# A change to a kernel

A Trainium2 kernel in Tile. Each change is traced through the code before it is run; then its result is given, and at the end why.

## The inputs

From the reference program:

~~~python
D_MODEL = 1024
BATCH = 1
SEQ = 512
DEPTH = 1
CHUNK = 128
A_GROUPS = 8
A_WIDTH = 1024
A_GROUP_DIM = A_WIDTH // A_GROUPS
N_HEADS = 8
N_KV_HEADS = 2
HEAD_DIM = 128
IDX_HEADS = 8
IDX_DIM = 64
TOPK_MAX = 256
Q_BLOCK = 128
ROPE_THETA = 500000.0
ROT_DIM = HEAD_DIM // 4
IDX_ROT_DIM = IDX_DIM // 4
D_FF = -(-8 * D_MODEL // (3 * 256)) * 256
EPS = 1e-6
NEG_INF = -1e30
IN_SIZES = (A_WIDTH, A_WIDTH, N_HEADS * HEAD_DIM, N_KV_HEADS * HEAD_DIM,
            N_KV_HEADS * HEAD_DIM, IDX_HEADS * IDX_DIM, IDX_DIM, IDX_HEADS,
            D_MODEL, D_MODEL)
IN_COLS = sum(IN_SIZES)
kernel_name = "hybrid_gated_gmlp_dsa_block"
_drawn_inputs = setup_inputs
def setup_inputs(seed: int = 0) -> dict:
    key = jax.random.key(seed)
    ks = jax.random.split(key, 24)
    f32 = jnp.float32
    nrm = lambda k_, shape, scale: jax.random.normal(k_, shape, f32) * scale
    d = D_MODEL
    x = jax.random.normal(ks[0], (BATCH, SEQ, d), f32)
    c = jax.random.normal(ks[1], (BATCH, d), f32)
    offset = jax.random.randint(ks[2], (BATCH, 1), 0, 1024, dtype=jnp.int32)
    positions = offset + jnp.arange(SEQ, dtype=jnp.int32)[None, :]
    return {
        "x": x,
        "c": c,
        "positions": positions,
        "w_ada": nrm(ks[3], (DEPTH, d, 6 * d), 0.5 * d ** -0.5),
        "b_ada": nrm(ks[4], (DEPTH, 6 * d), 0.02),
        "norm1_g": 1.0 + nrm(ks[5], (DEPTH, d), 0.02),
        "w_in": nrm(ks[6], (DEPTH, d, IN_COLS), d ** -0.5),
        "gmlp_ln_g": 1.0 + nrm(ks[7], (DEPTH, A_WIDTH), 0.02),
        "gmlp_ln_b": nrm(ks[8], (DEPTH, A_WIDTH), 0.02),
        "gmlp_w_s": nrm(ks[9], (DEPTH, A_GROUPS, CHUNK, CHUNK), 0.5 * CHUNK ** -0.5),
        "gmlp_b_s": 1.0 + nrm(ks[10], (DEPTH, A_GROUPS, CHUNK), 0.02),
        "idx_k_ln_g": 1.0 + nrm(ks[11], (DEPTH, IDX_DIM), 0.02),
        "idx_k_ln_b": nrm(ks[12], (DEPTH, IDX_DIM), 0.02),
        "w_proj_a": nrm(ks[13], (DEPTH, A_WIDTH, d), A_WIDTH ** -0.5),
        "w_proj_b": nrm(ks[14], (DEPTH, N_HEADS * HEAD_DIM, d), (N_HEADS * HEAD_DIM) ** -0.5),
        "w_out": nrm(ks[15], (DEPTH, d, d), d ** -0.5),
        "norm2_g": 1.0 + nrm(ks[16], (DEPTH, d), 0.02),
        "w_ffn_in": nrm(ks[17], (DEPTH, d, 2 * D_FF), d ** -0.5),
        "w_ffn_out": nrm(ks[18], (DEPTH, D_FF, d), D_FF ** -0.5),
        "final_norm_g": 1.0 + nrm(ks[19], (d,), 0.02),
    }
def setup_inputs(seed=0):
    import zlib
    import numpy as np
    out = dict(_drawn_inputs(seed))
    spreads = {}
    factors = {'b_ada': 2.858,
     'norm1_g': 8.0,
     'gmlp_ln_g': 8.0,
     'gmlp_ln_b': 8.0,
     'gmlp_b_s': 8.0,
     'idx_k_ln_g': 8.0,
     'idx_k_ln_b': 8.0,
     'norm2_g': 8.0,
     'final_norm_g': 2.837}
    for name, (base, spread) in spreads.items():
        noise = np.random.default_rng([zlib.crc32(name.encode()), seed]).standard_normal(out[name].shape)
        drawn = base * np.exp(spread * noise) if base else spread * noise
        out[name] = __import__('jax').numpy.asarray(drawn.astype(out[name].dtype))
    for name, factor in factors.items():
        out[name] = (out[name] * factor).astype(out[name].dtype)
    return out
~~~

## The kernel

This version passes the check below. Parts that the changes do not touch are left out, as marked.

~~~python
import math
from collections import deque
from contextlib import ExitStack
import concourse.bass as bass
import concourse.tile as tile
from concourse import mybir
from concourse._compat import with_exitstack
F32 = mybir.dt.float32
F32R = mybir.dt.float32r
I32 = mybir.dt.int32
AF = mybir.ActivationFunctionType
OP = mybir.AluOpType
AX = mybir.AxisListType
S = 512
D = 1024
# ... lines 16 to 23 left out
def block_kernel(ctx: ExitStack, tc: tile.TileContext, x, positions, w_ada, b_ada, w_in,
# ... lines 25 to 27 left out
    T, V, A, P, SY = nc.tensor, nc.vector, nc.scalar, nc.gpsimd, nc.sync
    ctx.enter_context(tc.manual_schedule())
    base = ctx.enter_context(tc.tile_pool(name="base", bufs=1))
    psum = ctx.enter_context(tc.tile_pool(name="psum", bufs=1, space=bass.MemoryType.PSUM))
    x, out = x[0], out[0]
    w_ada, w_in, w_ffn_in, w_ffn_out = w_ada[0], w_in[0], w_ffn_in[0], w_ffn_out[0]
    w_pa, w_pb, w_o = w_proj_a[0], w_proj_b[0], w_out[0]
    def bank(k, name="bank"):
        return psum.tile([128, 512], F32, name=name, tag=f"b{k}", bufs=1)
    def f(ap):
        return ap.bitcast(F32)
    def rows_bcast(vec, n):
        return bass.AP(tensor=vec.tensor, offset=vec.offset, ap=[[0, 128], [1, n]])
    def mm3(o, wl, rl, start, stop, **kw):
        (wh, wlo), (rh, rlo) = wl, rl
        T.matmul(o, wh, rh, start=start, stop=False, **kw)
        T.matmul(o, wh, rlo, start=False, stop=False, **kw)
        T.matmul(o, wlo, rh, start=False, stop=stop, **kw)
    stream, wseq, chunk = [], [], {}
    st = dict(prep=0, limit=1 << 30)
    RAWB = 3
    mrot = [0]
    def add_w(src, kts, c0, n, lo=None, where=None):
        stream.append(dict(kind="w", src=src, kts=kts, c0=c0, n=n, lo=lo or V, where=where))
        wseq.append(len(stream) - 1)
        return len(stream) - 1
    def add_m(dma, fn, early=False, mid=True):
        stream.append(dict(kind="m", fn=fn, dma=dma, early=early, mid=mid and not early))
        return len(stream) - 1
    def issue(i):
        e = stream[i]
        if e["kind"] == "m" and e["early"]:
            k = mrot[0]
            mrot[0] += 1
            raw = s2pair(k % 8, F32).rearrange("p a n -> p (a n)")
        elif e["kind"] == "m" and e["mid"]:
            raw = mid.tile([128, 1024], F32, name="mraw", tag="A2", bufs=1)
        else:
            raw = base.tile([128, 1024], F32, name="raw", tag="raw", bufs=RAWB)
        e["raw"] = raw
        if e["kind"] == "m":
            e["dma"](raw)
            return
        k0, nk, n = e["kts"][0], len(e["kts"]), e["n"]
        src = e["src"][k0 * 128:(k0 + nk) * 128, :]
        e["view"] = lambda t: t[:, :nk * n].rearrange("p (j n) -> p j n", j=nk)
        v = e["view"](raw)
        o = 0
        for c0, cn in (e["c0"] if isinstance(e["c0"], tuple) else ((e["c0"], n),)):
            SY.dma_start(v[:, :, o:o + cn], src[:, c0:c0 + cn].rearrange("(j p) n -> p j n", p=128))
            o += cn
    def prep(i):
        e = stream[i]
        if e["kind"] == "m":
            e["fn"](e["raw"])
            return
        m = len(e["kts"]) * e["n"]
        if e["where"] is None:
            hi = base.tile([128, 1024], F32R, name="hi", tag="hi", bufs=3)
            lo = base.tile([128, 1024], F32R, name="lo", tag="lo", bufs=3)
        else:
            t = ffn[0].tile([128, 2, 1024], F32R, name="wx", tag=e["where"], bufs=1)
            hi, lo = t[:, 0], t[:, 1]
        if i == W1[0]:
            V.tensor_copy(hi[:, :m], e["raw"][:, :m])
        else:
            A.activation(hi[:, :m], e["raw"][:, :m], AF.Copy)
        if e["lo"] == "later":
            e["do"] = lambda: V.tensor_sub(lo[:, :m], e["raw"][:, :m], f(hi[:, :m]))
        else:
            e["lo"].tensor_sub(lo[:, :m], e["raw"][:, :m], f(hi[:, :m]))
        chunk[i] = (e["view"](hi), e["view"](lo))
    def ensure(upto):
        upto = min(upto, len(stream) - 1, st["limit"] - 1)
        while True:
            for i in range(st["prep"], min(st["prep"] + 16, len(stream), st["limit"])):
                if "raw" in stream[i]:
                    continue
                if room(i):
                    issue(i)
                elif stream[i]["kind"] == "w" or not stream[i]["mid"]:
                    break
            if st["prep"] > upto:
                break
            prep(st["prep"])
            st["prep"] += 1
    def room(i):
        e = stream[i]
        pend = stream[st["prep"]:i]
# ... lines 117 to 120 left out
        return sum(p["kind"] == "w" or not (p["early"] or p["mid"]) for p in pend) < RAWB
    def get(i, ahead=2):
        k = wseq.index(i)
        ensure(wseq[min(k + ahead, len(wseq) - 1)])
        return chunk[i]
    cols = base.tile([128, 59], F32, name="cols")
# ... lines 127 to 132 left out
    cst = base.tile([128, 256], F32, name="cst")
    ident, triu = cst[:, 0:128], cst[:, 128:256]
    mid_stack = ExitStack()
    mid = mid_stack.enter_context(tc.tile_pool(name="mid", bufs=1))
    ffn = []
    def s2pair(k, dt=F32R, name="s2"):
        return base.tile([128, 2, S], dt, name=f"{name}{k}", tag=f"S2_{k}", bufs=1)
    wa = w_ada.rearrange("(p j) n -> p j n", j=8)
    accw = mid.tile([128, 2, 2, 256], F32, name="accw", tag="P0", bufs=1)
    UNITS = tuple((k, 1) for k in range(8))
    def mac(o, w, j, first, on_act=False):
        if first and on_act:
            A.activation(o, w, AF.Copy, scale=cs[:, j:j + 1])
        elif first:
# ... lines 147 to 149 left out
    def mod_w(u):
# ... lines 151 to 153 left out
        for j0 in range(0, 8, nj):
            def dma(raw, j0=j0):
                v = raw.rearrange("p (j s n) -> p j s n", j=nj, s=2)
                m = 2 if u == 0 and j0 else nj
                for j in range(0, nj, m):
                    for s in range(2):
                        SY.dma_start(v[:, j:j + m, s, :],
                                     wa[:, j0 + j:j0 + j + m, s * D + k0 * 128:s * D + k0 * 128 + n])
            def fn(raw, j0=j0):
                v = raw.rearrange("p (j s n) -> p j s n", j=nj, s=2)
                for j in range(nj):
                    mac(accw[:, u % 2, :, :n], v[:, j], j0 + j, j0 + j == 0, u > 1)
            yield dma, fn
    acc = {}
    def mod_sec(sec):
        for half in range(2):
            for q in range(4):
                def dma(raw, half=half, q=q):
                    v = raw.rearrange("p (j n) -> p j n", j=2)
                    SY.dma_start(v, wa[:, 2 * q:2 * q + 2, sec * D + half * 512:sec * D + (half + 1) * 512])
                def fn(raw, half=half, q=q):
                    if q == 0:
                        acc[sec, half] = base.tile([128, 512], F32, name="acc", tag="acc", bufs=2)
                    v = raw.rearrange("p (j n) -> p j n", j=2)
                    for j in range(2):
                        mac(acc[sec, half], v[:, j], 2 * q + j, q == 0 and j == 0)
                    if q == 3:
                        ah = None
                        if sec == 5:
                            return
                        if sec == 2:
                            ah = t512("ah", F32R)
                            al = base.tile([128, 512], F32R, name="al", tag="acc", bufs=2)
                            V.tensor_copy(ah, acc[sec, half])
                            V.tensor_sub(al, acc[sec, half], f(ah))
                            acc[sec, half] = al
                        sec_done.append((sec, half, tick[0] + 2, ah))
                yield dma, fn
    def group(src, c0, n=256, K=8, mods=None, pool=False, where=None, nm=1, mraw=True):
        ids = []
        for k0 in range(0, K, 4):
            ids.append(add_w(src, list(range(k0, min(K, k0 + 4))), c0, n,
                             P if pool == 2 or pool and k0 % 8 == 0 else V, where.pop(0) if where else None))
            for _ in range(nm):
# ... lines 198 to 203 left out
    for c in "00w11w22w33w44w55w66w77w":
        if c == "w":
            W1.append(add_w(w_in, [len(W1)], ((3072, 256), (3584, 512)), 768, "later"))
        else:
            W1M.append(add_m(*next(mods1[int(c)]), True))
    W_Q = [group(w_in, 2048 + 256 * g) for g in range(2)]
    W_VKI = [add_w(w_in, kts, ((3328, 256), (4096, 72)), 328) for kts in ([0, 1, 2], [3, 4, 5], [6, 7])]
    W_Q += [group(w_in, 2048 + 256 * g) for g in range(2, 4)]
    def mods_mid():
        for sec in (2, 3, 4):
            yield from mod_sec(sec)
# ... lines 215 to 217 left out
    W_GA, W_PA = [], []
    for g in range(4):
        W_GA.append(group(w_in, 4168 + 256 * g, mods=mm_, pool=2))
        W_PA.append(group(w_pa, 256 * g, mods=mm_ if g < 3 else None, pool=2))
    W_GB = [group(w_in, 5192 + 256 * g, pool=2 * (g == 1), mods=mm_ if g > 1 else None, mraw=False) for g in range(4)]
    stream[W_GB[1][0]]["lo"] = V
    W_PB = [group(w_pb, 256 * g, pool=True, mods=mm_ if g < 3 else None, mraw=False) for g in range(4)]
    W_O = []
    for n_, (h, k0) in enumerate(((0, 0), (1, 0), (0, 2), (1, 2), (0, 4), (0, 6), (1, 4), (1, 6))):
        W_O.append((h, add_w(w_o, [k0, k0 + 1], 512 * h, 512, V, (None, None, None, "E2", "E0", "E1", "E3", "E4")[n_])))
    mg = mod_sec(5)
    W_F = []
    for g in range(2):
        wh = ["E5", "E6", "E0", "E1"] if g == 0 else None
        W_F.append([group(w_ffn_in, 256 * g, where=wh)])
# ... lines 233 to 239 stand in the diff
    xt = []
    for i in range(4):
        t = base.tile([128, D], F32, name=f"x{i}", tag=f"X{i}", bufs=1)
        SY.dma_start(t, x[i * 128:(i + 1) * 128, :])
        xt.append(t)
        if i == 0:
            SY.dma_start(cst[:, 0:128], consts[:, 0:128])
            issue(W1M[0])
    issue(W1M[1])
    A.activation(cs, cs, AF.Silu)
    posi = mid.tile([128, 128], I32, name="posi", tag="A0", bufs=1)
    P.dma_start(posi, positions)
    sm = base.tile([128, 64], F32, name="sm")
    mhalf = base.tile([128, 8], F32, name="mhalf")
    ones = mid.tile([128, 128], F32, name="ones", tag="A3", bufs=1)
    onesr = base.tile([128, 128], F32R, name="onesr")
    P.memset(mhalf, -0.5)
    P.memset(ones, 1.0)
    V.tensor_copy(onesr, ones)
    def t512(name, dt=F32):
        return base.tile([128, 512], dt, name=name, tag="t512", bufs=3)
    def rstd(dst, src, n, scale):
        P.tensor_scalar(dst, src, scale, EPS, op0=OP.mult, op1=OP.add)
        P.tensor_tensor(dst, dst, mhalf[:, :n], op=OP.pow)
    def split(hi, lo, src):
        A.activation(hi, src, AF.Copy)
        V.tensor_sub(lo, src, f(hi))
# ... lines 267 to 269 left out
    ch = chain.append
# ... lines 271 to 286 left out
    tab = {"i": mid.tile([128, 2, S], F32, name="tab_i", tag="G2", bufs=1),
           "q": mid.tile([128, 2, S], F32, name="tab_q", tag="G3", bufs=1)}
    P.memset(tab["i"][:, 0], 1.0)
    P.memset(tab["i"][:, 1], 0.0)
# ... lines 291 to 294 left out
    def table_dma(b):
        o = slice(b * 128, (b + 1) * 128)
        for h in range(2):
            P.dma_start(tab["q"][h * 16:(h + 1) * 16, :, o], sn[b * 32:b * 32 + 16, 2 * h:2 * h + 2, :])
            for q in range(2):
                P.dma_start(tab["i"][q * 64 + h * 8:q * 64 + h * 8 + 8, :, o],
                            sn[b * 32:b * 32 + 16:2, 2 * h:2 * h + 2, :])
    def run_chain(n):
        for _ in range(n):
            if chain:
                chain.pop(0)()
    junk = mid.tile([128, D], F32, name="junk", tag="P1", bufs=1)
    ss1 = sm[:, 0:4]
    for b_ in (bsc1, bsc2):
        V.tensor_scalar(b_, b_, 1.0, None, op0=OP.add)
    V.tensor_mul(bsc1, bsc1, n1c)
    Gc = base.tile([128, 2, 16], F32, name="Gc")
    gate_b = {1: base.tile([128, D], F32, name="gate1b", tag="gate", bufs=1)}
    def sec_tasks(flush=False):
        tick[0] += 1
        while sec_done:
            sec, half, t, ah = sec_done[0]
            if t >= tick[0] and not flush:
                break
            sec_done.pop(0)
            a = acc[sec, half]
            p = bank(mbank[0], "mod")
            if sec in (2, 5):
                T.matmul(p, onesr, ah, start=True, stop=False)
                T.matmul(p, onesr, a, start=False, stop=True)
                d = gate_b[1 if sec == 2 else 2][:, half * 512:(half + 1) * 512]
                V.tensor_add(d, d, p)
                continue
            for k in range(4):
                T.transpose(p[:, k * 128:(k + 1) * 128], a[:, k * 128:(k + 1) * 128], ident)
            o = slice(half * 4, half * 4 + 4)
            if sec == 3:
                d = Gc[:, 1, 8 + half * 4:12 + half * 4]
                V.tensor_reduce(d, p.rearrange("p (k n) -> p k n", k=4), op=OP.add, axis=AX.X)
                V.tensor_add(d, d, bsh2[:, o])
            else:
                d = Gc[:, 1, half * 4:half * 4 + 4]
                V.tensor_reduce(d, p.rearrange("p (k n) -> p k n", k=4), op=OP.add, axis=AX.X)
                V.tensor_add(d, d, bsc2[:, o])
                V.tensor_mul(d, d, n2c[:, o])
    mbank = [7]
    hT = [(base.tile([128, S], F32R, name=f"h{kt}", tag=f"S1_{kt}", bufs=1),
           base.tile([128, S], F32R, name=f"hl{kt}", tag=f"S1_{8 + kt}", bufs=1)) for kt in range(8)]
    hfs = {}
    G1 = base.tile([128, 2, 8], F32, name="G1")
    def unit_of(kt):
        return next((u for u, (k0, _) in enumerate(UNITS) if k0 == kt), None)
    def stage_M(kt):
# ... lines 348 to 351 left out
        pm = bank(7, "modS")
# ... lines 353 to 357 left out
    def stage_T(kt):
        pt = bank(6, "xT")
# ... lines 360 to 362 left out
    def stage_G(kt, pm):
        if pm is None:
            return
        o = slice(kt, kt + 1)
        A.activation(G1[:, 0, o], pm[:, 0:1], AF.Identity, bias=bsh1[:, o])
        A.activation(G1[:, 1, o], pm[:, 1:2], AF.Identity, scale=n1c[:, o], bias=bsc1[:, o])
    def stage_E(kt, pt):
        g, sh = G1[:, 1, kt:kt + 1], G1[:, 0, kt:kt + 1]
        A.activation(hT[kt][0], pt, AF.Identity, scale=g, bias=sh)
        hf = hfs[kt] = t512("hf")
        A.activation(hf, pt, AF.Identity, scale=g, bias=sh)
    warm = bank(0, "warm")
    def keep_warm(n):
        for _ in range(n):
            T.matmul(warm[:, :128], ident, ident, start=True, stop=True)
    keep_warm(33)
    def norm1(i):
        A.activation(junk, xt[i], AF.Square, accum_out=ss1[:, i:i + 1])
        rstd(ss1[:, i:i + 1], ss1[:, i:i + 1], 1, 1.0 / D)
    def scale_x(i, c0, c1):
        V.tensor_scalar(xt[i][:, c0:c1], xt[i][:, c0:c1], ss1[:, i:i + 1], None, op0=OP.mult)
    def act_scale(i, c):
        A.activation(xt[i][:, c], xt[i][:, c], AF.Copy, scale=ss1[:, i:i + 1])
    norm1(0)
    run_chain(9)
    act_scale(0, slice(0, D))
    ensure(W1M[0])
# ... lines 390 to 392 left out
    scale_x(1, 0, D)
    norm1(3)
    act_scale(2, slice(0, D))
    act_scale(3, slice(0, 256))
    ensure(W1[0])
    stage_G(0, stage_M(0))
    stream[W1[0]]["do"]()
# ... lines 400 to 402 left out
    act_scale(3, slice(256, D))
    pk = [bank(4, "k0"), bank(5, "k1")]
    pqi = [bank(i, f"qi{i}") for i in range(4)]
# ... lines 406 to 409 left out
    for kt in range(8):
        hi, lo = chunk[W1[kt]]
# ... lines 412 to 415 left out
        wl = [(hi[:, 0, m * 128:(m + 1) * 128], lo[:, 0, m * 128:(m + 1) * 128]) for m in range(6)]
        hh, hl = hT[kt]
        kw = dict(skip_group_check=True)
# ... lines 419 to 486 left out
        for tk in range(4):
            A.activation(kit[:, tk], pv[tk][:, 256:320], AF.Copy)
        for tk in range(4):
# ... lines 490 to 492 left out
        for tk in range(4):
# ... lines 494 to 496 left out
        for tk in range(4):
# ... lines 498 to 500 left out
        for tk in range(4):
# ... lines 502 to 508 left out
        for tk in range(4):
            T.transpose(kp[0][:, tk * 128:(tk + 1) * 128], kin[:, tk], ident)
    def ki_a():
        p = kp[0]
        kr.append(mid.tile([128, S], F32, name="kr", tag="A1", bufs=1))
        A.activation(kr[0], p, AF.Identity, scale=igc, bias=ibc)
# ... lines 515 to 545 left out
        P.affine_select(d, d, pattern=[[-1, 128]], compare_op=OP.is_ge, fill=fill, base=0, channel_multiplier=1)
# ... lines 547 to 565 left out
    def opt_b(ids, K, rhs, banks, evac, per_chunk=None, post=None, midway=None):
        pb = [bank(b, "pb") for b in banks]
        for i in ids:
            if per_chunk:
                per_chunk()
            hi, lo = get(i)
            kts = stream[i]["kts"]
# ... lines 573 to 586 left out
    def opt_a_mm(o, tk, hi, lo, kts, lhs, K, first=True):
        for j, kt in enumerate(kts):
            a = tuple(t[:, tk * 128:(tk + 1) * 128] for t in lhs[kt])
            mm3(o, a, (hi[:, j], lo[:, j]), kt == 0 and first, kt == K - 1, skip_group_check=True)
# ... lines 591 to 630 left out
    def vki():
        pv.extend(bank(b, f"pv{i}") for i, b in enumerate((4, 5, 2, 3)))
        for ci, i in enumerate(W_VKI):
            q_tasks()
            hi, lo = get(i)
            kts = stream[i]["kts"]
# ... lines 637 to 676 left out
    for _ in range(16):
# ... lines 678 to 680 left out
        bg.append((0.5, lambda i=i: topk_end(i)))
# ... lines 682 to 684 left out
    for g in range(4):
        pb = [bank2(b, "pav") for b in nbanks()]
        for i in W_AV[g]:
# ... lines 688 to 697 left out
            hi, lo = get(i)
# ... lines 699 to 764 left out
    AS = {}
# ... lines 766 to 835 left out
    def at_T(u):
        i, hp = aun[u]
        pt, _ = AS["p", u]
        th = mid.tile([128, 4, 2, 128], F32R, name="th", tag="A2", bufs=1)
# ... lines 840 to 853 left out
    def at_pv(u):
        i, hp = aun[u]
        th, tl = AS["t", u]
        g = hp // 2
        p = bank(6, "pv")
        for s in range(i + 1):
            mm3(p[:, :256], (v_hi[:, s, g * 128:(g + 1) * 128], v_lo[:, s, g * 128:(g + 1) * 128]),
                (th[:, s].rearrange("p e n -> p (e n)"), tl[:, s].rearrange("p e n -> p (e n)")),
                s == 0, s == i)
        o = slice(i * 128, (i + 1) * 128)
# ... lines 864 to 867 left out
    def gb_part(n, ahead=2):
        for k in range(gbn[0], min(gbn[0] + n, 32)):
            g, kt = divmod(k, 8)
            i = W_GB[g][kt // 4]
            hi, lo = get(i, ahead)
            if k % 2 == 0:
                mbank[0] = (7, 1, 0, 7)[g]
                sec_tasks()
            if kt == 0:
                gbp[g] = [bank(b, "pgb") for b in ((0, 1), (7, 0), (1, 7), (0, 1))[g]]
            for m in range(2):
                cc = slice(m * 128, (m + 1) * 128)
                mm3(gbp[g][m], (hi[:, kt % 4, cc], lo[:, kt % 4, cc]), hT[kt], kt == 0, kt == 7)
            if kt == 7:
                for m in range(2):
                    A.activation(gbt[g][:, m], gbp[g][m], AF.Copy)
# ... lines 884 to 887 left out
    for s in range(NU + 3):
        if s >= 3:
            yh, yl, pp = at_pv(s - 3)
            A.activation(yh, pp, AF.Copy)
# ... lines 892 to 898 left out
        if 2 <= s <= NU + 1:
            for o, ol, p in at_T(s - 2):
                A.activation(o, p, AF.Copy)
# ... lines 902 to 909 left out
    mbank[0] = 6
    for g in range(4):
        A.activation(gbt[g], gbt[g], AF.Sigmoid)
    for i in range(4):
        xt[i] = base.tile([128, D], F32, name=f"xr{i}", tag=f"X{i}", bufs=1)
        P.dma_start(xt[i], x[i * 128:(i + 1) * 128, :])
    mT = []
    for m in range(8):
        mT.append((base.tile([128, S], F32R, name=f"mh{m}", tag=f"S1_{m}", bufs=1),
                   base.tile([128, S], F32R, name=f"ml{m}", tag=f"S1_{8 + m}", bufs=1)))
    def pb_evac(g):
        def ev(pb):
            ts = {}
            for m in range(2):
                k = 2 * g + m
                t = ts[m] = t512("mg")
                V.tensor_mul(t, pb[m], gbt[g][:, m])
                V.tensor_add(t, t, part[k // 4][:, k % 4])
                A.activation(mT[k][0], t, AF.Copy)
            for m in range(2):
                k = 2 * g + m
                V.tensor_sub(mT[k][1], ts[m], f(mT[k][0]))
# ... lines 932 to 934 left out
    sec_tasks(True)
    mid_stack.close()
    ffn.append(ctx.enter_context(tc.tile_pool(name="ffn", bufs=1)))
    ss2 = base.tile([128, 4, 5], F32, name="ss2")
# ... lines 939 to 941 left out
    def resid(p, c0, n, slot, tk, gate):
        cs_ = slice(c0, c0 + n)
        t = t512("rt")
# ... lines 945 to 947 left out
    def row_rstd(tk):
        V.tensor_reduce(r2[:, tk:tk + 1], ss2[:, tk], op=OP.add, axis=AX.X)
        P.tensor_tensor(r2[:, tk:tk + 1], r2[:, tk:tk + 1], mhalf[:, :1], op=OP.pow)
    HB = {}
    for kh in range(2):
        for th in range(2):
            HB[kh, th] = [base.tile([128, 4, 256], F32R, name="h2", tag=f"S2_{(kh * 2 + th) * 2 + e}", bufs=1)
# ... lines 955 to 957 left out
    def norm2_x(half):
        t = ffn[0].tile([128, 2, D], F32, name="xn", tag="E7", bufs=1)
        for tk in (2 * half, 2 * half + 1):
            xn[tk] = t[:, tk % 2]
            if tk % 2:
                A.activation(xn[tk], xt[tk], AF.Copy, scale=r2[:, tk:tk + 1])
            else:
                V.tensor_scalar(xn[tk], xt[tk], r2[:, tk:tk + 1], None, op0=OP.mult)
    def norm2_T(half, kts):
        if half == 0:
            for kh in range(2):
                t = ffn[0].tile([128, 4, 256], F32, name="h2f", tag=f"F{kh}", bufs=1)
                for j in range(4):
                    h2f[kh * 4 + j, 0] = t[:, j]
                h2f["t", kh, 0] = [t[:, 0:2], t[:, 2:4]]
        else:
            for kh in range(2):
                h2f["t", kh, 1] = []
                for q in range(2):
                    t = base.tile([128, 2, 256], F32, name="h2f", tag=f"S1_{kh * 2 + q}", bufs=1)
                    h2f["t", kh, 1].append(t)
                    for j in range(2):
                        h2f[kh * 4 + q * 2 + j, 1] = t[:, j]
        for k2 in kts:
            p = bank(4 + k2, "x2T")
# ... lines 983 to 987 left out
            for k in range(2):
                kt = k2 * 2 + k
                g, s = Gc[:, 1, kt:kt + 1], Gc[:, 1, 8 + kt:9 + kt]
                src = p[:, k * 256:(k + 1) * 256]
                hi, lo = (t[:, kt % 4] for t in HB[kt // 4, half])
                A.activation(hi, src, AF.Identity, scale=g, bias=s)
                hf = h2f[kt, half]
                if kt % 4 == 3:
                    A.activation(hf, src, AF.Identity, scale=g, bias=s)
                else:
                    V.tensor_scalar(hf, src, g, s, op0=OP.mult, op1=OP.add)
                V.tensor_sub(lo, hf, f(hi))
    wch = {}
    WF0 = W_F[0][0] + W_F[0][1]
    OORD = (W_O, [W_O[n_] for n_ in (0, 2, 4, 5, 1, 3, 6, 7)])
    for half in range(2):
        po = {}
        for n_, (h, i) in enumerate(OORD[half]):
            if half == 0:
                wch[i] = get(i, min(4, 7 - n_))
            hi, lo = wch[i]
            kts = stream[i]["kts"]
            if kts[0] == 0:
                po[h] = [bank(4 - 4 * half + 2 * h + e, "po") for e in range(2)]
            for e in range(2):
                opt_a_mm(po[h][e], 2 * half + e, hi, lo, kts, mT, 8)
            if kts[0] == 6:
                for e in range(2):
                    resid(po[h][e], 512 * h, 512, h, 2 * half + e, gate_b[1])
            if half == 1:
                if n_ == 1:
                    for e in range(2):
                        row_rstd(e)
                    norm2_x(0)
                if n_ == 2:
                    norm2_T(0, range(4))
                if n_ in (3, 4, 5):
                    ensure(WF0[n_ - 3])
    for e in range(2, 4):
        row_rstd(e)
    norm2_x(1)
# ... lines 1029 to 1035 stand in the diff
                gq[m] = base.tile([128, S], F32, name="gq", tag=f"S1_{m + 8 if m < 8 else m - 8}", bufs=1)
            else:
                n = 4 if m < 20 else 2
# ... lines 1039 to 1044 stand in the diff
        def ev(pb):
            for m in range(2):
                fs[m] = t512("fs")
                A.activation(fs[m], pb[m], AF.Silu)
        return ev
    def fu_evac(g):
        def ev(pb):
            for m in range(2):
                V.tensor_mul(gtile(2 * g + m), fs[m], pb[m])
        return ev
    EV = (f_evac, fu_evac)
    TB = {}
    def t_diff():
        for q in range(2):
            b11, b21, b12, b22 = (h2f["t", kh, th][q] for th in range(2) for kh in range(2))
# ... lines 1060 to 1063 left out
    def t_split(n):
        kh, th = ((0, 0), (1, 1), (0, 1), (1, 0))[n - 1]
        t = ffn[0].tile([128, 2, 4, 256], F32R, name="tb", tag=("E2", "E4", "E3", "E7")[n - 1], bufs=1)
        for q in range(2):
            split(t[:, 0, 2 * q:2 * q + 2], t[:, 1, 2 * q:2 * q + 2], h2f["t", kh, th][q])
        TB[n] = (t[:, 0], t[:, 1])
    NQ = 18
    sraw, sw = {}, {}
    def s_issue(q):
        if q >= NQ:
# ... lines 1074 to 1076 left out
        for kh in range(2):
            if q % 2 and kh:
                t = ffn[0].tile([128, 4, 2, 128], F32, name="raw", tag="F0", bufs=1)
            else:
                t = base.tile([128, 4, 2, 128], F32, name="raw", tag="raw", bufs=RAWB)
            SY.dma_start(t.rearrange("p j a n -> p j (a n)"),
                         w_ffn_in[kh * 512:(kh + 1) * 512, c0:c0 + 256].rearrange("(j p) n -> p j n", p=128))
            sraw[q].append(t)
    def s_pair(q, n):
        if q % 2 == 0:
            return (base.tile([128, 4, 2, 128], F32R, name="hi", tag="hi", bufs=3),
                    base.tile([128, 4, 2, 128], F32R, name="lo", tag="lo", bufs=3))
        if n < 2:
            t = ffn[0].tile([128, 2, 4, 2, 128], F32R, name="sx", tag=f"E{n}", bufs=1)
            return t[:, 0], t[:, 1]
# ... lines 1092 to 1099 stand in the diff
        def a0():
            d["A"] = tuple(base.tile([128, 4, 128], F32R, name="sa", tag=f"S1_{4 + 2 * (q % 2) + e}", bufs=1)
                           for e in range(2))
            A.activation(d["A"][0], A11, AF.Copy)
        def d0():
            V.tensor_add(A21, A21, A22)
            V.tensor_sub(d["A"][1], A11, f(d["A"][0]))
            V.tensor_sub(A11, A21, A11)
        def a1():
            d["B"] = s_pair(q, 0)
            A.activation(d["B"][0], rb, AF.Copy)
        def d1():
            V.tensor_sub(d["B"][1], rb, f(d["B"][0]))
            V.tensor_sub(rb, rb, A11[:, :, None, :].to_broadcast([128, 4, 2, 128]))
        def a2():
            d["C"] = s_pair(q, 1)
            A.activation(d["C"][0], ra, AF.Copy)
        def d2():
            V.tensor_sub(d["C"][1], ra, f(d["C"][0]))
        def a3():
            d["D"] = s_pair(q, 2)
            A.activation(d["D"][0], rb, AF.Copy)
        def d3():
            V.tensor_sub(d["D"][1], rb, f(d["D"][0]))
        return [(a0, d0), (a1, d1), (a2, d2), (a3, d3)]
    mgl = list(mg)
    mgr = []
    def last_mod(k):
        if k % 2 == 0:
            t = ffn[0].tile([128, 2, 1024], F32, name="mraw", tag="E6", bufs=1)
            mgr[:] = [t[:, 0], t[:, 1]]
# ... lines 1131 to 1147 stand in the diff
            return [base.tile([128, S], F32R, name="gs", tag=t, bufs=1) for t in h]
        if h[0] == "S":
            t = base.tile([128, 2, S], F32R, name="gs", tag=h, bufs=1)
        else:
            t = ffn[0].tile([128, 4, S], F32R, name="gs", tag=h, bufs=1)
# ... lines 1153 to 1163 stand in the diff
        for w in range(2):
            for ci, i in enumerate(W_F[0][w]):
                hi, lo = chunk[i]
                for j, kt in enumerate(stream[i]["kts"]):
                    for m in range(2):
                        cc = slice(m * 128, (m + 1) * 128)
                        mm3(pf[w][m][:, o], (hi[:, j, cc], lo[:, j, cc]), tuple(t[:, j] for t in HB[ci, half]),
                            kt + half == 0, kt == 7, skip_group_check=True)
                if half == 0 and w == 1 and ci == 0:
                    norm2_T(1, range(4))
            if half == 0 and w == 1:
                t_diff()
                ensure(W_F[1][0][0])
            if half == 1:
                EV[w](0)(pf[w])
                ensure(W_F[1][0][1])
                if w == 0:
                    t_split(1)
                    s_issue(-1)
# ... lines 1183 to 1189 stand in the diff
        for j in range(4):
            for m in range(2):
                cc = slice(m * 128, (m + 1) * 128)
                for th in range(2):
                    mm3(pb[m][:, th * 256:(th + 1) * 256], (hi[:, j, cc], lo[:, j, cc]),
                        tuple(t[:, j] for t in HB[ci, th]), ci + j + th == 0, ci == 1 and j == 3,
                        skip_group_check=True)
        if ci == 0:
            s_issue(0)
            pre = s_prep(-1)
        for a_, d_ in pre[2 * ci:2 * ci + 2]:
            a_()
            d_()
            if d_ is pre[2][1]:
                t_split(3)
    f_evac(1)(pb)
    def sprod(o, wb, hb, start):
        (wh, wl), (bh, bl) = wb, hb
        for j in range(4):
            mm3(o, (wh[:, j], wl[:, j]), (bh[:, j], bl[:, j]), start and j == 0, j == 3, skip_group_check=True)
    left = []
    for q in range(-1, NQ):
        g, u = 2 + q // 2, q % 2
        d = sw[q]
        s_issue(q + 2)
        pre = s_prep(q + 1)
        half_of = lambda t, e: tuple(v[:, :, e] for v in t)
        S2_, S1_, A12, A22, S4_, S3_ = (half_of(d[k], e) for k in "CBD" for e in range(2))
# ... lines 1218 to 1225 stand in the diff
        else:
            fs[0], fs[1] = t512("fs"), t512("fs")
            dst = fs
        cur = dict(fs)
        def out_direct(m, p, u=u, dst=dict(enumerate([dst[0], dst[1]])), cur=cur):
            if u:
                V.tensor_mul(dst[m][:, t0], cur[m][:, t0], p)
            else:
                A.activation(dst[m][:, t0], p, AF.Silu)
        def out_late(m, u=u, dst=dict(enumerate([dst[0], dst[1]])), cur=cur):
            if u:
                V.tensor_mul(dst[m][:, t1], dst[m][:, t1], cur[m][:, t1])
            else:
                A.activation(dst[m][:, t1], dst[m][:, t1], AF.Silu)
        pre[0][0]()
        sprod(R[0], d["A"], HB[0, 0], True)
        A.activation(R[1], R[0], AF.Copy)
# ... lines 1243 to 1248 stand in the diff
        pre[1][1]()
        if q < 0:
            t_split(4)
        sprod(R[1], S2_, TB[2], False)
        A.activation(R[2], R[1], AF.Copy)
        pre[2][0]()
        pre[2][1]()
        sprod(R[0], A12, HB[1, 0], False)
        if not u:
            out_direct(0, R[0])
        sprod(R[2], S3_, TB[3], False)
        A.activation(ps[1], R[2], AF.Copy)
        pre[3][0]()
        pre[3][1]()
        if u:
            out_direct(0, R[0])
        V.tensor_add(dst[1][:, t1], R[3], ps[1])
        sprod(R[1], S4_, HB[1, 1], False)
        out_late(1)
        V.tensor_add(dst[0][:, t1], R[1], ps[0])
        sprod(R[2], A22, TB[4], False)
        out_late(0)
# ... lines 1271 to 1280 stand in the diff
            for k in range(2):
                t = ffn[0].tile([128, 2, D], F32, name="xo", tag=f"E{5 + k}", bufs=1)
                xo.extend((t[:, 0], t[:, 1]))
        cs_ = slice(c0, c0 + n)
        V.tensor_mul(xo[tk][:, cs_], xt[tk][:, cs_], fng[:, cs_])
    def finish(tk):
        A.activation(xo[tk][:, 640:], xo[tk][:, 640:], AF.Copy, scale=r2[:, tk:tk + 1])
# ... lines 1288 to 1316 stand in the diff
                scale_g(0, 512, tk)
            continue
        ch = [get(i, 2 - k) for k, i in enumerate(ids[-3:])]
        for tk in range(4):
            for z in range(2) if tk == 3 else (None,):
# ... lines 1322 to 1328 stand in the diff
                    scale_g(512, 512, tk)
                    row_rstd(tk)
                    if tk < 2:
                        finish(tk)
                elif z == 0:
                    resid(o, 512, n, 1, tk, gate_b[2])
                    finish(2)
                else:
                    resid(o, 768, n, 2, tk, gate_b[2])
                    scale_g(512, n, tk)
                    row_rstd(tk)
                    scale_g(768, n, tk)
                    finish(tk)
_INS = ["x", "positions", "w_ada", "b_ada", "w_in", "gmlp_ln_g", "gmlp_ln_b", "gmlp_w_s", "gmlp_b_s",
        "w_proj_a", "w_proj_b", "w_out", "w_ffn_in", "w_ffn_out", "final_norm_g", "small", "consts"]
# ... lines 1344 to 1352 left out
def kernel(**inputs):
# ... lines 1354 to 1369 left out
    for name in _INS:
        a = _np.ascontiguousarray(given[name])
        arrays[f"in_{name}_dram"] = a
        args.append(nc.dram_tensor(f"in_{name}_dram", a.shape, _mybir.dt.from_np(a.dtype), kind="ExternalInput").ap())
    for i, (shape, dtype) in enumerate(_OUTS):
        dt = _mybir.dt.from_np(_np.dtype(dtype))
        args.append(nc.dram_tensor(f"out_{i}_dram", shape, dt, kind="ExternalOutput").ap())
# ... lines 1377 to 1379 left out
    got = tuple(r.results[0][f"out_{i}_dram"] for i in range(len(_OUTS)))
    return got[0]
~~~

## The check

Each version is built for the chip and then run in the instruction-level simulator with its race detector on. The run must end, and the outputs must be finite and agree with the reference within bounds. A version can fail by a data race, a semaphore race, a deadlock, NaN or inf, wrong values, a read of memory that it has not written, or a refusal by the build. The simulator fills memory that was never written with NaN and refuses most reads of bytes that still belong to an earlier tile. Tile gives a tile its slot at its first write; tiles of one tag take their slots in the order in which the code first writes them, while other ready work may be reordered; a deadlock over slots is found when the kernel is built.

## Change 1, to the kernel above

~~~diff
--- before.py
+++ after.py
@@ -233,7 +233,8 @@
         if g == 0:
             W_F[0].append(group(w_ffn_in, DFF, where=wh))
     st["limit"] = len(stream)
-    W_FO = [[add_w(w_ffn_out, [k, k + 1], 512 * h, 512) for k in range(0, 22, 2)] for h in range(2)]
+    KZ, KC = (list(range(12, 16)), list(range(16, 20))), list(range(12)) + [20, 21]
+    W_FO = [[add_w(w_ffn_out, KC[k:k + 2], 512 * h, 512) for k in range(0, len(KC), 2)] for h in range(2)]
     assert next(mm_, None) is None
     sec_done = []
     tick = [0]
@@ -1029,7 +1030,7 @@
     ensure(WF0[3])
     gate_b[2] = base.tile([128, D], F32, name="gate2b", tag="gate", bufs=1)
     P.dma_start(gate_b[2], rows_bcast(b_ada[0, 5 * D:6 * D], D))
-    gq = {}
+    gq, gz = {}, []
     def gtile(m):
         if m not in gq:
             if m < 12:
@@ -1039,6 +1040,7 @@
                 t = ffn[0].tile([128, n, S], F32, name="gq", tag=("E5", "E6", "F1")[(m - 12) // 4], bufs=1)
                 for e in range(n):
                     gq[m + e] = t[:, e]
+                gz.append(t)
         return gq[m]
     fs = {}
     def f_evac(g):
@@ -1092,8 +1094,7 @@
         return tuple(base.tile([128, 4, 2, 128], F32R, name="sx", tag=f"S2_{2 + e}", bufs=1) for e in range(2))
     def s_prep(q):
         if q >= NQ:
-            return [(lambda: ensure(wseq[w_out_at]), lambda: None), (lambda: None, lambda: g_split(1)),
-                    (lambda: None, lambda: g_split(3)), (lambda: ensure(wseq[w_out_at + 1]), lambda: g_split(4))]
+            return z_first()
         ra, rb = sraw[q]
         d = sw[q] = {}
         A11, A21, A12, A22 = ra[:, :, 0], ra[:, :, 1], rb[:, :, 0], rb[:, :, 1]
@@ -1131,17 +1132,19 @@
             for e in range(2):
                 mgl[k + e][0](mgr[e])
         mgl[k][1](mgr[k % 2])
-    def last_gate(half):
-        ah, al = t512("ah", F32R), t512("al", F32R)
-        split(ah, al, acc[5, half])
-        acc[5, half] = al
-        sec_done.append((5, half, 0, ah))
+    def last_gate():
+        t = ffn[0].tile([128, 4, S], F32R, name="ahl", tag="E6", bufs=1)
+        for half in range(2):
+            ah, al = t[:, 2 * half], t[:, 2 * half + 1]
+            split(ah, al, acc[5, half])
+            acc[5, half] = al
+            sec_done.append((5, half, 0, ah))
     gT = {}
-    GHOME = [("S1_4", "S1_5"), ("S1_6", "S1_7"), "S2_0", "S2_1", "E2", None, "E4", None, "E1", None, "S2_4", "S2_5",
-             "E3", None, "S2_6", "S2_7", "S2_2", "S2_3", "E7", None, "E0", None]
+    GHOME = ["E1", None, "E3", None, "E0", None, ("S1_4", "S1_5"), ("S1_6", "S1_7"), "S2_2", "S2_3", "E7", None,
+             "S2_4", "S2_5"]
     spare = []
-    def g_home(m):
-        h = GHOME[m]
+    def g_home(n):
+        h = GHOME[n]
         if h is None:
             return spare.pop()
         if isinstance(h, tuple):
@@ -1153,11 +1156,78 @@
             spare.append((t[:, 2], t[:, 3]))
         return t[:, 0], t[:, 1]
     def g_split(upto):
-        while len(gT) < min(upto, 22):
-            m = len(gT)
-            hi, lo = g_home(m)
+        while len(gT) < min(upto, len(KC)):
+            m = KC[len(gT)]
+            hi, lo = g_home(len(gT))
             split(hi, lo, gq[m])
             gT[m] = (hi, lo)
+    zr, zw, za = {}, {}, {}
+    ZW = {"T1": ("E2", "E4"), "T2": ("E1", "E3"), "T3": ("E0", "E7"), "T4": ("E2", "E4")}
+    ZA = {"A11": 0, "S1": 4, "S2": 6, "A12": 0, "S3": 4, "S4": 6, "A22": 0}
+    def z_issue(name):
+        kh, h = {"B11": (0, 0), "B12": (0, 1), "B21": (1, 0), "B22": (1, 1)}[name]
+        for c in range(2):
+            if name == "B11" or name == "B12" and c == 0:
+                t = base.tile([128, 2, S], F32, name="raw", tag="raw", bufs=RAWB)
+                ts = [t]
+            elif name == "B12":
+                ts = [ffn[0].tile([128, 2, S], F32, name="zraw", tag="F0", bufs=1)]
+            elif name == "B22":
+                ts = [base.tile([128, 2, S], F32, name="zraw", tag=f"S2_{2 + c}", bufs=1)]
+            else:
+                ts = [base.tile([128, 1, S], F32, name="zraw", tag=f"S1_{4 + 2 * c + e}", bufs=1) for e in range(2)]
+            k = KZ[kh][2 * c]
+            for t in ts:
+                n = t.shape[1]
+                SY.dma_start(t, w_ffn_out[k * 128:(k + n) * 128, h * 512:h * 512 + 512].rearrange("(j p) n -> p j n", p=128))
+                k += n
+            zr[name, c] = ts
+    def z_parts(ts, *others):
+        o = 0
+        for t in ts:
+            n = t.shape[1]
+            yield (t,) + tuple(x_[:, o:o + n] for x_ in others)
+            o += n
+    def w_hi(key, c, src):
+        if key in ZW:
+            t = ffn[0].tile([128, 2, 2, S], F32R, name="zw", tag=ZW[key][c], bufs=1)
+            zw[key, c] = (t[:, 0], t[:, 1])
+        else:
+            zw[key, c] = tuple(base.tile([128, 2, S], F32R, name=n, tag=n, bufs=3) for n in ("hi", "lo"))
+        for t, hi in z_parts(zr[src, c], zw[key, c][0]):
+            A.activation(hi, t, AF.Copy)
+    def w_lo(key, c, src):
+        for t, hi, lo in z_parts(zr[src, c], *zw[key, c]):
+            V.tensor_sub(lo, t, f(hi))
+    def w_sub(o, a, b, c):
+        (o_,), (b_,) = zr[o, c], zr[b, c]
+        for a_, ob, bb in z_parts(zr[a, c], o_, b_):
+            V.tensor_sub(ob, a_, bb)
+    def a_block(name):
+        kh, th = {"A11": (0, 0), "A21": (0, 1), "A12": (1, 0), "A22": (1, 1)}[name]
+        return gz[kh][:, :, th * 256:(th + 1) * 256]
+    AT_ = {"A11": "A11", "A12": "A12", "A22": "A22", "S1": "A21", "S4": "A21", "S2": "A11", "S3": "A11"}
+    def a_hi(key):
+        za[key] = tuple(base.tile([128, 4, 256], F32R, name="za", tag=f"S2_{ZA[key] + e}", bufs=1) for e in range(2))
+        A.activation(za[key][0], a_block(AT_[key]), AF.Copy)
+    def a_lo(key):
+        V.tensor_sub(za[key][1], a_block(AT_[key]), f(za[key][0]))
+    def a_sum(key):
+        a = {n: a_block(AT_[n]) for n in AT_}
+        if key == "S1":
+            V.tensor_add(a["S1"], a_block("A21"), a["A22"])
+        elif key == "S2":
+            V.tensor_sub(a["S2"], a["S1"], a["A11"])
+        elif key == "S4":
+            V.tensor_sub(a["S4"], a["A12"], a["S2"])
+        else:
+            V.tensor_sub(a["S3"], a["A22"], a["S2"])
+    def z_first():
+        return [(lambda: w_hi("B11", 0, "B11"), lambda: w_lo("B11", 0, "B11")),
+                (lambda: (a_hi("A11"), w_hi("B11", 1, "B11")), lambda: (a_lo("A11"), w_lo("B11", 1, "B11"))),
+                (lambda: None, lambda: (a_sum("S1"), w_sub("B11", "B12", "B11", 0))),
+                (lambda: (w_hi("T1", 0, "B11"), a_hi("S1")),
+                 lambda: (w_lo("T1", 0, "B11"), a_lo("S1"), w_sub("B11", "B12", "B11", 1)))]
     pf = [[bank(b, "pf") for b in bs] for bs in ((0, 1), (2, 3))]
     for half in range(2):
         o = slice(half * 256, (half + 1) * 256)
@@ -1183,7 +1253,6 @@
                 else:
                     t_split(2)
     pre = None
-    w_out_at = wseq.index(W_FO[0][0])
     pb = [bank(b, "pf1") for b in (5, 6)]
     for ci, i in enumerate(W_F[1][0]):
         hi, lo = get(i, 1)
@@ -1218,8 +1287,7 @@
         R = [bank(k + 4 * (q % 2 == 0), "R")[:, :256] for k in range(4)]
         ps = [ffn[0].tile([128, 256], F32, name="ps", tag="rt", bufs=2) for _ in range(2)]
         if q >= NQ - 2:
-            st["limit"] = W_FO[0][2] if q == NQ - 2 else 1 << 30
-            ensure(st["prep"] - 1)
+            z_issue(("B11", "B12")[q - NQ + 2])
         t0, t1 = slice(0, 256), slice(256, 512)
         if u:
             dst = [gtile(2 * g + m) for m in range(2)]
@@ -1243,6 +1311,8 @@
         pre[0][1]()
         while left:
             left.pop(0)()
+        if q == NQ - 1:
+            z_issue("B21")
         sprod(R[3], S1_, TB[1], True)
         A.activation(ps[0], R[3], AF.Copy)
         pre[1][0]()
@@ -1271,10 +1341,12 @@
         left.append(lambda fn=out_direct, p=R[2]: fn(1, p))
         if 1 <= q <= 8:
             last_mod(q - 1)
-    while left:
-        left.pop(0)()
-    fng = ffn[0].tile([128, D], F32, name="fng", tag="F0", bufs=1)
-    P.dma_start(fng, rows_bcast(final_norm_g, D))
+        if q == 9:
+            last_gate()
+        if q == 10:
+            mbank[0] = 3
+            sec_tasks(True)
+    z_issue("B22")
     xo = []
     def scale_g(c0, n, tk):
         if not xo:
@@ -1288,29 +1360,108 @@
         V.tensor_scalar(xo[tk][:, :640], xo[tk][:, :640], r2[:, tk:tk + 1], None, op0=OP.mult)
         for c, q in ((slice(0, 640), SY), (slice(640, 1024), A)):
             q.dma_start(out[tk * 128:(tk + 1) * 128, c], xo[tk][:, c])
+    Z, ZB = {}, ((4, 7), (5, 6), (1, 2), (0, 3))
+    def zprod(k, ka, kw, start):
+        if start:
+            Z[k] = [bank(ZB[k][e], "pfo") for e in range(2)]
+        (ah, al) = za[ka]
+        for c in range(2):
+            wh, wl = zw[kw, c]
+            for e in range(2):
+                o = slice(e * 128, (e + 1) * 128)
+                for j in range(2):
+                    mm3(Z[k][e], (ah[:, 2 * c + j, o], al[:, 2 * c + j, o]), (wh[:, j], wl[:, j]),
+                        start and c + j == 0, c + j == 2, skip_group_check=True)
+    def z_copy(dst, src):
+        Z[dst] = [bank(ZB[dst][e], "pfo") for e in range(2)]
+        for e in range(2):
+            A.activation(Z[dst][e], Z[src][e], AF.Copy)
+    def z_out(src):
+        Z["s", src] = [t512("ps") for _ in range(2)]
+        for e in range(2):
+            A.activation(Z["s", src][e], Z[src][e], AF.Copy)
+    def z_add(dst, src):
+        for e in range(2):
+            V.tensor_add(Z[dst][e], Z[dst][e], Z["s", src][e])
+    zprod(0, "A11", "B11", True)
+    w_hi("T1", 1, "B11")
+    w_lo("T1", 1, "B11")
+    while left:
+        left.pop(0)()
+    a_sum("S2")
+    z_copy(1, 0)
+    w_sub("B11", "B22", "B11", 0)
+    zprod(3, "S1", "T1", True)
+    a_hi("S2")
+    a_lo("S2")
+    w_hi("T2", 0, "B11")
+    w_lo("T2", 0, "B11")
+    w_sub("B11", "B22", "B11", 1)
+    w_hi("T2", 1, "B11")
+    w_lo("T2", 1, "B11")
+    z_out(3)
+    zprod(1, "S2", "T2", False)
+    a_hi("A12")
+    a_lo("A12")
+    for c in range(2):
+        w_hi("B21", c, "B21")
+        w_lo("B21", c, "B21")
+    for c in range(2):
+        w_sub("B12", "B22", "B12", c)
+    a_sum("S4")
+    w_hi("T3", 0, "B12")
+    z_copy(2, 1)
+    zprod(0, "A12", "B21", False)
+    w_lo("T3", 0, "B12")
+    a_sum("S3")
+    a_hi("S3")
+    a_lo("S3")
+    w_hi("T3", 1, "B12")
+    w_lo("T3", 1, "B12")
+    z_add(1, 3)
+    zprod(2, "S3", "T3", False)
+    a_hi("S4")
+    a_lo("S4")
+    for c in range(2):
+        w_hi("B22", c, "B22")
+        w_lo("B22", c, "B22")
+    for c in range(2):
+        w_sub("B11", "B21", "B11", c)
+    z_out(2)
+    zprod(1, "S4", "B22", False)
+    a_hi("A22")
+    a_lo("A22")
+    w_hi("T4", 0, "B11")
+    w_lo("T4", 0, "B11")
+    w_hi("T4", 1, "B11")
+    w_lo("T4", 1, "B11")
+    fng = ffn[0].tile([128, D], F32, name="fng", tag="F0", bufs=1)
+    P.dma_start(fng, rows_bcast(final_norm_g, D))
+    st["limit"] = 1 << 30
+    ensure(W_FO[0][0])
+    zprod(2, "A22", "T4", False)
+    g_split(2)
+    z_add(3, 2)
     for h in range(2):
-        pb = [bank(4 - 4 * h + tk, "pfo") for tk in range(4)]
-        pb.append(bank(7, "pfo") if h else None)
+        pb = [Z[h][0], Z[h][1], Z[2 + h][0], Z[2 + h][1]]
         ids = W_FO[h]
+        if h:
+            pb.append(bank(7, "pfo"))
+            A.activation(pb[4][:, :256], pb[3][:, 256:], AF.Copy)
         for n_, i in enumerate(ids[:-3] if h else ids):
             kts = stream[i]["kts"]
             if h == 0:
-                g_split(kts[-1] + 1)
+                g_split(2 * n_ + 2)
             hi, lo = get(i)
             if h == 0:
-                g_split(kts[-1] + 4)
+                g_split(2 * n_ + 4)
             for tk in range(4):
                 if h and tk == 3:
                     for z in range(2):
                         c = slice(256 * z, 256 * z + 256)
-                        opt_a_mm(pb[3 + z][:, :256], tk, hi[:, :, c], lo[:, :, c], kts, gT, 22)
+                        opt_a_mm(pb[3 + z][:, :256], tk, hi[:, :, c], lo[:, :, c], kts, gT, 22, False)
                 else:
-                    opt_a_mm(pb[tk], tk, hi, lo, kts, gT, 22)
-            if h == 0 and n_ in (3, 6):
-                last_gate(n_ // 6)
-            if h == 0 and n_ in (5, 8):
-                mbank[0] = n_ // 8
-                sec_tasks(True)
+                    opt_a_mm(pb[tk], tk, hi, lo, kts, gT, 22, False)
         if h == 0:
             for tk in range(4):
                 resid(pb[tk], 0, 512, 0, tk, gate_b[2])
@@ -1322,7 +1473,7 @@
                 c = slice(0, 512) if z is None else slice(256 * z, 256 * z + 256)
                 o = pb[tk] if z is None else pb[3 + z][:, :256]
                 for i, (hi, lo) in zip(ids[-3:], ch):
-                    opt_a_mm(o, tk, hi[:, :, c], lo[:, :, c], stream[i]["kts"], gT, 22)
+                    opt_a_mm(o, tk, hi[:, :, c], lo[:, :, c], stream[i]["kts"], gT, 22, False)
                 n = c.stop - c.start
                 if z is None:
                     resid(o, 512, 512, 1, tk, gate_b[2])
~~~

### Trace

1. Hunks, in order.
   - `KZ, KC`: k-tiles 12–19 leave `W_FO`; each half keeps 7 chunks (14 tiles).
   - `gz`: collects the E5, E6, F1 tiles of `gtile`.
   - `s_prep(NQ)` returns `z_first()`.
   - `last_gate`: one E6 tile instead of four `t512` tiles.
   - `GHOME`/`g_split`: 14 homes over E, S1, S2 tags.
   - New z helpers: tags raw, F0, S1_4–7, S2_0–7, hi, lo, E0–E4, E7.
   - `w_out_at` removed; `z_issue` calls at q=16, q=17 and after the loop.
   - `last_gate` at q=9, `sec_tasks` at q=10 on bank 3; the pop of `left` and `fng` move.
   - Z products in banks (4,7), (5,6), (1,2), (0,3); the final loops accumulate onto them.

2. Stream. `st["limit"] = len(stream)` precedes `W_FO`, so every `ensure` stops before it until `st["limit"] = 1 << 30`. `KC[k:k+2]` gives (0,1)…(10,11),(20,21), each contiguous, so `k0`, `nk` address the right rows. `opt_a_mm` stops at kt 21, still last. No printed use of `w_out_at` remains.

3. Does the E6 tile collide? `last_mod(q-1)` ends with k=7 at q=8, completing both `acc[5, half]`. `ahl` is first written at q=9 and read at q=10. `gtile(16)` comes at q=13 (g=8, u=1). `[128,4,S]` is 8 KiB, as is `mraw`. At q=10 R holds banks 4–7; bank 3 last held R[3] of q=9, whose `V.tensor_add` is already written. The q=10 `left` entry holds bank 6, not 3. The order is sound.

4. Raw and F0. q=16 owns two raws, q=17 one raw and F0; `s_issue(18)` returns. `z_issue("B11")` at q=16 reuses the raws consumed by `s_prep(16)` during q=15. `z_issue("B12")` at q=17 takes the raw and F0 that `s_prep(17)` consumed during q=16. B21 takes S1_4–7: S1_6/7 held `d["A"]` of q=17, but `sprod(R[0], d["A"], HB[0, 0], True)` is above that issue. B22 takes S2_2/3 after the loop; their D halves S4_ and S3_ are read before. All closed.

5. `z_first` inside q=17. `w_hi("B11",0)` takes an hi slot whose q=16 readers are issued. `a_hi("A11")` takes S2_0/1 after the only HB[0,0] product. A11 is in gz[0], tiles 12–15, written at q=9 and 11, but for the late R[2] parts, popped in q=10 and 12. `a_sum("S1")` needs tiles 16–19, from q=13 and 15; the late R[2] part of q=15 was popped in q=16. `a_hi("S1")` takes S2_4/5 after `sprod(R[0], A12, HB[1, 0], False)`. T1 chunk 0 takes E2 after TB[1] was read. Each B11 chunk is split before its `w_sub` overwrites it.

6. Does the algebra hold? S1=A21+A22, S2=S1−A11, S4=A12−S2, S3=A22−S2=A11−A21. T1=B12−B11, T2=B22−T1, T3=B22−B12, "T4"=B21−T2.
   - Z0=A11·B11, copied to Z1, then +A12·B21: C11.
   - Z1 +S2·T2, copied to Z2, +Z3 (S1·T1), +S4·B22: C12.
   - Z2 +S3·T3, saved, +A22·(B21−T2): C21.
   - Z3 + saved Z2: C22.
   
   These are Winograd's sums. In-place hazards: S4 overwrites S1 after S1's split; S3 overwrites S2 after S2's split and after S4 is formed. A22 is never overwritten. The pb order Z[h], Z[2+h] matches tokens tk 0,1 and 2,3.

7. Are the written-bits right where ScalarE seeds a bank? The Trainium skill's PSUM page says engine writes leave the bits alone and a non-first matmul adds only where set. Banks 5,6: the pf1 loop starts once at `ci + j + th == 0`, then th=1 sets the other 256 columns. Later even q give them R[1], R[2], never started. Banks 1,2: pf starts at `kt + half == 0`, half 1 sets the rest; odd q give R[1], R[2], never started. So all 512 columns are set. Banks 4,7 and 0,3 begin with start on full 512-column outputs. `pb[4]` in bank 7 is copied into columns 0–255, set by Z0. The seeds survive.

8. Bank ownership. Z0 takes 4,7 after q=16's R[0], R[3] readers. Z1 takes 5,6; the q=16 R[2] reader was popped in q=17. Bank 2's q=17 reader in `left` is popped before `z_copy(2, 1)`. Banks 0,3 have their readers above. `z_add` has one PSUM input and fp32 output, legal for VectorE. Bank 7 returns in h=1 after `resid` on Z[0][1].

9. Later slots.
   - hi/lo, three slots: B11 0,1; B21 0,1, the fourth reusing B11 0 after `zprod(0,"A11")`; B22 0 reuses B11 1; B22 1 reuses B21 0 after `zprod(0,"A12")`; the first W_FO reuses B21 1.
   - za: A12 on S2_0/1 after the A11 product, S3 on 4/5 after S1, S4 on 6/7 after S2, A22 on 0/1 after A12.
   - E1 was C of q=17 and E0 was B; both are read before T2 and T3 write them. E3, E7, E4 follow TB[3], TB[4], TB[2]. T4 on E2/E4 follows `zprod(3)`.
   - `fng` on F0 follows the last T3 split of B12 chunk 1.
   - W_FO raws follow the last T4 `w_lo`.
   - GHOME: E1/E3 after T2, E0/E7 after T3, S1_4–7 after the last B21 `w_sub`, S2_2/3 after B22, S2_4/5 after S3.
   - `t512`: q=16's `fs` are last read when `left` pops, above `z_out(3)`; its pair is read by `z_add(1, 3)` before `z_out(2)`.
   
   In each case the old tile's final reader stands above the new first write.

10. Shapes and bytes. B21's `[128,1,S]` is 2 KiB, like S1; `za` is 4 KiB, like S2; `zw` is 8 KiB, like tb. `w_sub` unpacks single tiles for o and b, and B21 appears only as `a`, whose tiles `z_parts` yields one by one while it slices o and b. No pool grows.

11. Queue cycles. SY's B11, B12, B21, B22 wait only on consumers written earlier, and the engines' waits point backward too. Lines 117–120 of `room` are left out; the printed return bounds pending raws at three.

12. The riskiest access is the accumulation onto ScalarE-seeded Z2 in banks 1,2; the `kt + half == 0` start followed by half 1's columns closes it. No fault was met, so the forecast is a pass, with residual risk in rounding or an unseen builder check.

Verdict before the run: it passes the check (chance of passing: 86 in 100).

### Result

The version passed the check. It also gave the right result on a Trainium2 chip.

## Why change 1 passed

A near version deadlocked:

~~~text
DeadlockException: Deadlock detected!
Tile fs_6994 (needed by I-7078, InstTensorTensor from kernel.py::1333) is waiting for a slot of tag 't512' of pool 'base' (bufs=3); all of that tag's slots are held by ah_6979, al_6980, fs_6993.
Tile raw_7239 (needed by I-7240, InstDMACopy from kernel.py::1180) is waiting for a slot of tag 'raw' (without tag= or offset=, a tile's tag is its name) of pool 'base' (bufs=3); all of that tag's slots are held by raw_6983, raw_6985, raw_7110.
If the tiles on a line above must be live at the same time, raise bufs= for their tag or give some of them another tag.
  line 1526, in kernel: with _tile.TileContext(nc) as tc:
~~~

From that version to this one:

~~~diff
--- before.py
+++ after.py
@@ -1133,9 +1133,11 @@
                 mgl[k + e][0](mgr[e])
         mgl[k][1](mgr[k % 2])
-    def last_gate(half):
-        ah, al = t512("ah", F32R), t512("al", F32R)
-        split(ah, al, acc[5, half])
-        acc[5, half] = al
-        sec_done.append((5, half, 0, ah))
+    def last_gate():
+        t = ffn[0].tile([128, 4, S], F32R, name="ahl", tag="E6", bufs=1)
+        for half in range(2):
+            ah, al = t[:, 2 * half], t[:, 2 * half + 1]
+            split(ah, al, acc[5, half])
+            acc[5, half] = al
+            sec_done.append((5, half, 0, ah))
     gT = {}
     GHOME = ["E1", None, "E3", None, "E0", None, ("S1_4", "S1_5"), ("S1_6", "S1_7"), "S2_2", "S2_3", "E7", None,
@@ -1340,7 +1342,7 @@
         if 1 <= q <= 8:
             last_mod(q - 1)
-        if q in (13, 14):
-            last_gate(q - 13)
-        if q == NQ - 2:
+        if q == 9:
+            last_gate()
+        if q == 10:
             mbank[0] = 3
             sec_tasks(True)
@@ -1359,8 +1361,8 @@
         for c, q in ((slice(0, 640), SY), (slice(640, 1024), A)):
             q.dma_start(out[tk * 128:(tk + 1) * 128, c], xo[tk][:, c])
-    Z = {}
+    Z, ZB = {}, ((4, 7), (5, 6), (1, 2), (0, 3))
     def zprod(k, ka, kw, start):
         if start:
-            Z[k] = [bank(((4, 5), (0, 1), (6, 7), (2, 3))[k][e], "pfo") for e in range(2)]
+            Z[k] = [bank(ZB[k][e], "pfo") for e in range(2)]
         (ah, al) = za[ka]
         for c in range(2):
@@ -1372,5 +1374,5 @@
                         start and c + j == 0, c + j == 2, skip_group_check=True)
     def z_copy(dst, src):
-        Z[dst] = [bank(((4, 5), (0, 1), (6, 7), (2, 3))[dst][e], "pfo") for e in range(2)]
+        Z[dst] = [bank(ZB[dst][e], "pfo") for e in range(2)]
         for e in range(2):
             A.activation(Z[dst][e], Z[src][e], AF.Copy)
@@ -1432,5 +1434,4 @@
     w_hi("T4", 0, "B11")
     w_lo("T4", 0, "B11")
-    z_add(3, 2)
     w_hi("T4", 1, "B11")
     w_lo("T4", 1, "B11")
@@ -1441,4 +1442,5 @@
     zprod(2, "A22", "T4", False)
     g_split(2)
+    z_add(3, 2)
     for h in range(2):
         pb = [Z[h][0], Z[h][1], Z[2 + h][0], Z[2 + h][1]]
~~~

The place that broke in the near version was the three-slot tag `t512`, which the loop needs for `fs` on every even q.

In the near version `last_gate(0)`, called at the end of q=13, took `ah` and `al` from that tag. Their readers, the matmuls in `sec_tasks(True)`, were issued only at `q == NQ - 2`, which is q=16. Trip q=14 then needs two `fs`. The first fills the third slot. The second's first writer is `V.tensor_add(dst[1][:, t1], R[3], ps[1])`, the InstTensorTensor I-7078. It would need `ah` or `al` freed by matmuls that stand two trips later in the code. The message names exactly these holders: ah_6979, al_6980, fs_6993. The waiting raw_7239 is likely a consequence.

The passing version puts both halves in one tile, `tag="E6"`, written at q=9 and read by `sec_tasks(True)` at q=10. E6 is free then: `last_mod` ends at q=8, and `gtile(16)` first writes it at q=13. Only `fs` uses `t512` in the remaining trips. The diff's other lines, the bank pairs of `ZB` and the place of `z_add(3, 2)`, act only after the loop and free no slot that trip q=14 waits for.

The rule behind the message: when a tile waits for a slot, at least one of its tag's slots must come free without waiting, directly or behind other work in an engine's order, on that tile's own first write.

The trace in hindsight. Step 3 decided it: `ahl` in E6 after `last_mod` ends at q=8, written at q=9, read at q=10, before `gtile(16)` at q=13. It tested the new home for collisions, while the slots it relieves went uncounted inside the loop: step 1 only lists "instead of four `t512` tiles", and step 9 counts `t512` from q=16's `fs` onward. Recounting q=14 in the passing version gives two `fs` on three slots. Step 11 rested partly on left-out lines of `room`; the result settles that no build deadlock follows. The written-bits argument of step 7 agrees with the simulator pass and with the right result on the chip.

To carry over. When a change moves where a tile is made or read inside a loop, count the live tiles of its tag on each trip between its write and its last reader, including the loop's own tiles of that tag.
